# A change to a kernel

A Trainium2 kernel in Tile. Each change is traced through the code before it is run; then its result is given, and at the end why.

## The reference

~~~python
import math
import jax, jax.numpy as jnp
from jax import lax
import numpy as np
D_MODEL = 1024
BATCH = 1
SEQ = 1024
DEPTH = 2
DEC_BATCH = 1
DEC_SEQ = 32
PAST_LEN = 128
CHUNK = 64
N_A = DEPTH // 2
N_B = DEPTH - N_A
D_MIX = D_MODEL
CONV_W = 3
N_HEADS = 16
HEAD_DIM = D_MODEL // N_HEADS
D_ATT = N_HEADS * HEAD_DIM
D_FF = 2816
Q_BLOCK = 128
EPS = 1e-6
kernel_name = "yoco_shortconv_fox_convffn_step"
def _rmsnorm(x, g):
    xf = x.astype(jnp.float32)
    y = xf * lax.rsqrt(jnp.mean(xf * xf, axis=-1, keepdims=True) + EPS)
    return (y * g.astype(jnp.float32)).astype(x.dtype)
def _causal_dwconv(x, ctx, w):
    T = x.shape[1]
    xp = jnp.concatenate([ctx.astype(x.dtype), x], axis=1)
    y = xp[:, 0:T] * w[0]
    for i in range(1, CONV_W):
        y = y + xp[:, i:i + T] * w[i]
    return y, xp[:, T:]
def _mixer_a(h, ctx, w_in, conv_w, w_out):
    gb, gc, u = jnp.split(h @ w_in, 3, axis=-1)
    z, new_ctx = _causal_dwconv(gc * u, ctx, conv_w)
    return (gb * z) @ w_out, new_ctx
def _conv_ffn(h, ctx, w_up, conv_w, w_down):
    up = h @ w_up
    upc, new_ctx = _causal_dwconv(up, ctx, conv_w)
    g, v = jnp.split(upc, 2, axis=-1)
    return (jax.nn.silu(g) * v) @ w_down, new_ctx
def _fox_attend(q, k, v, cq, ck, qpos, kpos):
    s = jnp.einsum('bqhd,bkhd->bhqk', q, k).astype(jnp.float32) * (HEAD_DIM ** -0.5)
    s = s + jnp.swapaxes(cq, 1, 2)[..., :, None] - jnp.swapaxes(ck, 1, 2)[..., None, :]
    mask = kpos[None, :] <= qpos[:, None]
    s = jnp.where(mask, s, -jnp.inf)
    p = jax.nn.softmax(s, axis=-1)
    return jnp.einsum('bhqk,bkhd->bqhd', p.astype(v.dtype), v)
def _fox_mix(q, k_all, v_all, logf_all):
    B, T = q.shape[0], q.shape[1]
    Tk = k_all.shape[1]
    c = jnp.cumsum(logf_all.astype(jnp.float32), axis=1)
    cq = c[:, Tk - T:]
    kpos = jnp.arange(Tk)
    qpos = jnp.arange(Tk - T, Tk)
    if T % Q_BLOCK == 0:
        nb = T // Q_BLOCK
        qb = jnp.moveaxis(q.reshape(B, nb, Q_BLOCK, N_HEADS, HEAD_DIM), 1, 0)
        cqb = jnp.moveaxis(cq.reshape(B, nb, Q_BLOCK, N_HEADS), 1, 0)
        pb = qpos.reshape(nb, Q_BLOCK)
        ob = lax.map(lambda a: _fox_attend(a[0], k_all, v_all, a[1], c, a[2], kpos), (qb, cqb, pb))
        return jnp.moveaxis(ob, 0, 1).reshape(q.shape)
    return _fox_attend(q, k_all, v_all, cq, c, qpos, kpos)
def _trunk(x, sa, sf, past_k, past_v, past_logf,
           a_norm, w_a_in, a_conv_w, w_a_out, kv_norm, w_kv, b_f, b_norm, w_q, w_o,
           ffn_norm, w_ffn_up, ffn_conv_w, w_ffn_down, final_norm):
    B, T, _ = x.shape
    new_sa, new_sf = [], []
    k_new = v_new = logf_new = None
    k_all = v_all = logf_all = None
    for l in range(DEPTH):
        if l < N_A:
            y, st = _mixer_a(_rmsnorm(x, a_norm[l]), sa[l], w_a_in[l], a_conv_w[l], w_a_out[l])
            new_sa.append(st)
        else:
            j = l - N_A
            if j == 0:
                kvf = _rmsnorm(x, kv_norm) @ w_kv
                k_new = kvf[..., :D_ATT].reshape(B, T, N_HEADS, HEAD_DIM)
                v_new = kvf[..., D_ATT:2 * D_ATT].reshape(B, T, N_HEADS, HEAD_DIM)
                logf_new = jax.nn.log_sigmoid(kvf[..., 2 * D_ATT:].astype(jnp.float32)
                                              + b_f.astype(jnp.float32))
                if past_k is None:
                    k_all, v_all, logf_all = k_new, v_new, logf_new
                else:
                    k_all = jnp.concatenate([past_k.astype(k_new.dtype), k_new], axis=1)
                    v_all = jnp.concatenate([past_v.astype(v_new.dtype), v_new], axis=1)
                    logf_all = jnp.concatenate([past_logf.astype(jnp.float32), logf_new], axis=1)
            q = (_rmsnorm(x, b_norm[j]) @ w_q[j]).reshape(B, T, N_HEADS, HEAD_DIM)
            o = _fox_mix(q, k_all, v_all, logf_all)
            y = o.reshape(B, T, D_ATT) @ w_o[j]
        x = x + y
        f, st = _conv_ffn(_rmsnorm(x, ffn_norm[l]), sf[l], w_ffn_up[l], ffn_conv_w[l], w_ffn_down[l])
        new_sf.append(st)
        x = x + f
    return (_rmsnorm(x, final_norm), jnp.stack(new_sa), jnp.stack(new_sf),
            k_new, v_new, logf_new.astype(x.dtype))
def setup_inputs(seed: int = 0) -> dict:
    key = jax.random.key(seed)
    ks = jax.random.split(key, 24)
    f32 = jnp.float32
    nrm = lambda k, shape, s: jax.random.normal(k, shape, f32) * s
    gain = lambda k, shape: 1.0 + 0.01 * jax.random.normal(k, shape, f32)
    w_kv = nrm(ks[9], (D_MODEL, 2 * D_ATT + N_HEADS), D_MODEL ** -0.5)
    w_kv = w_kv.at[:, 2 * D_ATT:].multiply(0.1)
    return {
        "x_prompt": nrm(ks[0], (BATCH, SEQ, D_MODEL), 1.0),
        "x_sample": nrm(ks[1], (DEC_BATCH, DEC_SEQ, D_MODEL), 1.0),
        "state_conv_a": nrm(ks[2], (N_A, DEC_BATCH, CONV_W - 1, D_MIX), 1.0),
        "state_ffn_conv": nrm(ks[3], (DEPTH, DEC_BATCH, CONV_W - 1, 2 * D_FF), 1.0),
        "cache_k": nrm(ks[4], (DEC_BATCH, PAST_LEN, N_HEADS, HEAD_DIM), 1.0),
        "cache_v": nrm(ks[5], (DEC_BATCH, PAST_LEN, N_HEADS, HEAD_DIM), 1.0),
        "cache_logf": jax.nn.log_sigmoid(4.0 + 0.1 * jax.random.normal(ks[6], (DEC_BATCH, PAST_LEN, N_HEADS), f32)),
        "a_norm": gain(ks[7], (N_A, D_MODEL)),
        "w_a_in": nrm(ks[8], (N_A, D_MODEL, 3 * D_MIX), D_MODEL ** -0.5),
        "a_conv_w": nrm(ks[10], (N_A, CONV_W, D_MIX), CONV_W ** -0.5),
        "w_a_out": nrm(ks[11], (N_A, D_MIX, D_MODEL), D_MIX ** -0.5),
        "kv_norm": gain(ks[12], (D_MODEL,)),
        "w_kv": w_kv,
        "b_f": 4.0 + 0.1 * jax.random.normal(ks[13], (N_HEADS,), f32),
        "b_norm": gain(ks[14], (N_B, D_MODEL)),
        "w_q": nrm(ks[15], (N_B, D_MODEL, D_ATT), D_MODEL ** -0.5),
        "w_o": nrm(ks[16], (N_B, D_ATT, D_MODEL), D_ATT ** -0.5),
        "ffn_norm": gain(ks[17], (DEPTH, D_MODEL)),
        "w_ffn_up": nrm(ks[18], (DEPTH, D_MODEL, 2 * D_FF), D_MODEL ** -0.5),
        "ffn_conv_w": nrm(ks[19], (DEPTH, CONV_W, 2 * D_FF), CONV_W ** -0.5),
        "w_ffn_down": nrm(ks[20], (DEPTH, D_FF, D_MODEL), D_FF ** -0.5),
        "final_norm": gain(ks[21], (D_MODEL,)),
    }
def reference(x_prompt, x_sample, state_conv_a, state_ffn_conv, cache_k, cache_v, cache_logf,
              a_norm, w_a_in, a_conv_w, w_a_out, kv_norm, w_kv, b_f, b_norm, w_q, w_o,
              ffn_norm, w_ffn_up, ffn_conv_w, w_ffn_down, final_norm):
    weights = (a_norm, w_a_in, a_conv_w, w_a_out, kv_norm, w_kv, b_f, b_norm, w_q, w_o,
               ffn_norm, w_ffn_up, ffn_conv_w, w_ffn_down, final_norm)
    Bp = x_prompt.shape[0]
    sa0 = jnp.zeros((N_A, Bp, CONV_W - 1, D_MIX), x_prompt.dtype)
    sf0 = jnp.zeros((DEPTH, Bp, CONV_W - 1, 2 * D_FF), x_prompt.dtype)
    y_prompt, p_conv_a, p_ffn_conv, p_k, p_v, p_logf = _trunk(
        x_prompt, sa0, sf0, None, None, None, *weights)
    y_sample, s_conv_a, s_ffn_conv, s_k, s_v, s_logf = _trunk(
        x_sample, state_conv_a, state_ffn_conv, cache_k, cache_v, cache_logf, *weights)
    return (y_prompt, y_sample, p_conv_a, p_ffn_conv, p_k, p_v, p_logf,
            s_conv_a, s_ffn_conv, s_k, s_v, s_logf)
_drawn_inputs = setup_inputs
def setup_inputs(seed=0):
    import zlib
    import numpy as np
    out = dict(_drawn_inputs(seed))
    spreads = {}
    factors = {'cache_logf': 200.0,
     'a_norm': 3.829,
     'kv_norm': 157.76,
     'b_norm': 200.0,
     'ffn_norm': 26.765,
     'final_norm': 163.425,
     'cache_k': 29.063,
     'cache_v': 37.474}
    for name, (base, spread) in spreads.items():
        noise = np.random.default_rng([zlib.crc32(name.encode()), seed]).standard_normal(out[name].shape)
        drawn = base * np.exp(spread * noise) if base else spread * noise
        out[name] = __import__('jax').numpy.asarray(drawn.astype(out[name].dtype))
    for name, factor in factors.items():
        out[name] = (out[name] * factor).astype(out[name].dtype)
    return out
~~~

## The kernel

This version passes the check below. Parts that the changes do not touch are left out, as marked.

~~~python
from contextlib import ExitStack, contextmanager
from itertools import zip_longest
import numpy as np
import concourse.bass as bass
import concourse.bacc as bacc
import concourse.tile as tile
from concourse import mybir
from concourse.bass_utils import run_bass_kernel_spmd
from concourse.masks import make_identity
F32 = mybir.dt.float32
BF = mybir.dt.bfloat16
F32R = mybir.dt.float32r
AF = mybir.ActivationFunctionType
OP = mybir.AluOpType
D = 1024
SEQ = 1024
DEC = 32
# ... lines 18 to 20 left out
DFF = 2816
EPS = 1e-6
TT = SEQ + DEC
S0 = SEQ
PAD = 2
TC = TT + PAD
CA = ((0, 384), (384, 768), (768, TT))
LO, HI = slice(0, 64), slice(64, 128)
HALF = ((LO, HI), (HI, LO))
CH = ((0, 352), (352, 704), (704, TT))
HALVES = ((0, TT // 2), (TT // 2, TT))
HB = TT // 2
QB = HB // 2
SIDE = TT // 12
WID = TT + 2 * PAD
ENDS = tuple((i, i + TT // 4) for i in range(0, TT, TT // 4))
NK = D // 128
NF = DFF // 128
# ... lines 39 to 45 left out
WIDE = ''.join(t * n for t, (n, _) in BANKS.items())
AHEAD = 30
MATMULS = 6
def spread(c, before, less=0):
    cut = [(max(c[0], a), min(c[1], b), i) for i, (a, b) in enumerate(((0, SEQ), (SEQ, TT)), 1)]
    if not before:
        return [(slice(*c), slice(*c))]
    return [(slice(a, b), slice(a + i * before - less, b + i * before - less)) for a, b, i in cut if a < b]
class InOrder:
    def __init__(self, tc, engine):
        self.tc, self.engine = tc, engine
    def __getattr__(self, name):
        f = getattr(self.engine, name)
        return lambda *a, **k: self.tc.keep_in_program_order(f(*a, **k))
class Strict:
# ... lines 61 to 63 left out
    def __getattr__(self, name):
        return getattr(self.nc, name)
class Net:
    def __init__(self, ctx, tc, a):
# ... lines 68 to 71 left out
        self.sm = ctx.enter_context(tc.tile_pool(name="sm", bufs=2))
        self.dr = ctx.enter_context(tc.tile_pool(name="dr", bufs=1, space=bass.MemoryType.DRAM))
        self.wide = True
        self.turn = 0
        self.xd = [[self.dr.tile([128, HB], F32, name=f"xd{m}{i}") for i in range(2)] for m in range(NK)]
        self.last = []
        self.ready = []
        self.jobs, self.due, self.step = [], {}, 0
    @contextmanager
    def strict(self):
        nc, self.nc = self.nc, Strict(self.tc, self.nc)
        yield
# ... lines 84 to 103 stand in the diff
        return self.xp.tile(shape or [128, TT], dt, name=name, tag="x")
    def slot(self, name, shape=None, dt=F32, tag="slot", bufs=None):
        return self.ph.tile(shape or [128, TT], dt, name=name, tag=tag, **({"bufs": bufs} if bufs else {}))
    def temp(self, name):
        return self.slot(name, None, F32, *self.temps)
    @contextmanager
    def phase(self, bufs, temps=("slot", None), banks=BANKS):
        self.temps, self.banks, self.rtag = temps, banks, ("slot", None) if temps[0] == "slot" else ("rs", 1)
        with (self.tc.tile_pool(name="ph", bufs=bufs) as self.ph,
              self.tc.tile_pool(name="ps", bufs=1, space=bass.MemoryType.PSUM) as self.ps):
            yield
    def spilled(self, m):
        return zip(self.xd[m], (slice(*c) for c in HALVES))
# ... lines 117 to 119 left out
    def load(self, x, m):
        x[m] = self.keep(f"x{m}")
        for d, cs in self.spilled(m):
            self.nc.sync.dma_start(x[m][:, cs], d)
    def bank(self, tag):
        n, w = self.banks[tag]
        return self.ps.tile([128, w], F32, name="pb_" + tag, tag=tag, bufs=n)
    def dbank(self):
        if not self.wide or self.banks is UPBANKS:
            return self.bank("d")
        tag = WIDE[self.turn % len(WIDE)]
        self.turn += 1
        return self.bank(tag)
# ... lines 133 to 144 stand in the diff
        return t
    def consts(self):
        nc, a = self.nc, self.a
        self.gain = self.const("gain", a["gains"], [128, 6, NK])
        self.kq = self.cp.tile([128, 2, NK], F32, name="kq")
        nc.vector.tensor_copy(self.kq[:, 0], self.gain[:, 2])
        nc.vector.tensor_scalar(self.kq[:, 1], self.gain[:, 3], HD ** -0.5, None, op0=OP.mult)
        self.ident = self.cp.tile([128, 128], F32, name="ident")
        make_identity(nc, self.ident)
        self.ones = self.cp.tile([128, 128], F32, name="ones")
# ... lines 155 to 157 left out
    def staged(self, src, raw=None):
        nc = self.nc
        raw = raw or self.wp.tile([128, NK, 128], F32, name="wraw", bufs=1)
        nc.sync.dma_start(raw, src.rearrange("p (k c) -> p k c", c=128))
        h, l = (self.wp.tile([128, NK, 128], F32R, name=n, tag="w") for n in ("wh", "wl"))
        self.ready.append((h, l))
        yield
        self.nc.scalar.activation(h, raw, AF.Copy)
# ... lines 166 to 168 left out
    def weights(self, src, gain=None, keep=False, cuts=((0, 8),)):
        nc = self.nc
        raw = self.wp.tile([128, NK, 128], F32, name="wraw", bufs=1)
        src = src.rearrange("p (k c) -> p k c", c=128)
        for i, j in cuts:
            nc.sync.dma_start(raw[:, i:j], src[:, i:j])
        if gain is not None:
            n = 128 // len(gain)
            for i, g in enumerate(gain):
                cs = slice(i * n, (i + 1) * n)
                nc.gpsimd.tensor_mul(raw[:, :, cs], raw[:, :, cs], g[:, :, None].to_broadcast([128, NK, n]))
        h, l = (self.keep(n, [128, NK, 128], F32R) if keep else self.wp.tile([128, NK, 128], F32R, name=n, tag="w")
                for n in ("wh", "wl"))
        for i, j in cuts:
            nc.scalar.activation(h[:, i:j], raw[:, i:j], AF.Copy)
            nc.vector.tensor_sub(l[:, i:j], raw[:, i:j], h[:, i:j].bitcast(F32))
        return h, l
    def split(self, src, name, gain=None, keep=True, cuts=((slice(0, TT), slice(0, TT)),)):
        nc = self.nc
        h, l = ((self.keep if keep else self.slot)(name + i, dt=F32R) for i in "hl")
        for d, p in cuts:
            if gain is None:
                self.high = nc.scalar.activation(h[:, d], src[:, p], AF.Copy)
                nc.vector.tensor_sub(l[:, d], src[:, p], h[:, d].bitcast(F32))
            else:
                self.high = nc.scalar.activation(h[:, d], src[:, p], AF.Copy, scale=gain)
                nc.vector.scalar_tensor_tensor(l[:, d], src[:, p], gain, h[:, d].bitcast(F32),
                                               op0=OP.mult, op1=OP.subtract)
        return h, l
    def chain(self, ps, w, xs, c, ks=None):
# ... lines 199 to 205 left out
    def start(self, acc, fresh):
        self.acc, self.fresh, self.raws, self.rs = acc, fresh, [], None
    def outer(self, w, xs, cuts):
        ps = [self.dbank()[:, :c[1] - c[0]] for c in cuts]
        for k in range(NK):
            for t, c in zip(ps, cuts):
                self.chain(t, w, xs, c, range(k, k + 1))
        return ps
    def unit(self, src, xs, dst, before=0):
        nc = self.nc
        h, l = self.ready.pop(0) if self.ready else self.weights(src)
        w = [(h[:, k], l[:, k]) for k in range(NK)]
        if self.fresh:
            for t, c in zip(self.outer(w, xs, CH), CH):
                for p, d in spread(c, before):
                    nc.scalar.activation(dst[:, d], t[:, p.start - c[0]:p.stop - c[0]], AF.Copy)
            self.raws.append((dst, before))
# ... lines 223 to 226 left out
        for c in CH:
            ps = self.dbank()[:, :c[1] - c[0]]
            self.chain(ps, w, xs, c)
            for p, d in spread(c, before):
                nc.vector.tensor_mul(dst[:, d], ps[:, p.start - c[0]:p.stop - c[0]], self.rs[:, p])
    def settle(self):
        for r, c in self.rstd(self.acc):
            for t, before in self.raws:
                for p, d in spread(c, before):
# ... lines 236 to 245 left out
    def rstd(self, acc, cuts=CH):
        out = self.rs = self.slot("rstd", None, F32, *self.rtag)
        for c in cuts:
            for _ in self.rstd_steps(acc, out, c):
                pass
            yield out[:, slice(*c)], c
    def rstd_steps(self, acc, out, c, own=False):
        nc = self.nc
        cs, n = slice(*c), (c[1] - c[0]) // SIDE
        def bank():
            return self.bank(self.spare()) if own else self.dbank()
        ps = bank()[:SIDE, :n]
# ... lines 258 to 261 left out
        nc.scalar.activation(e, ps, AF.Sqrt, bias=self.epst[:SIDE], scale=1.0 / D)
        yield
        nc.vector.tensor_scalar(w, ps, -0.5 / D, -0.5 * EPS, op0=OP.mult, op1=OP.add)
# ... lines 265 to 267 left out
        nc.vector.scalar_tensor_tensor(r, e, 1.5, r, op0=OP.add, op1=OP.mult)
# ... lines 269 to 272 left out
        ps = bank()[:, :c[1] - c[0]]
        nc.tensor.matmul(ps, self.ones[:SIDE], dg.rearrange("p n c -> p (n c)"), start=True, stop=True)
        nc.scalar.activation(out[:, cs], ps, AF.Copy)
# ... lines 276 to 278 left out
    def tokenwise(self, weight, acts, x, scale, units=(), lag=False):
        g, hurry = len(acts), not units
        banks, wide = self.singles(self.spare()), self.singles()
        acc, out = self.keep("acc"), self.keep("rstd")
        def add(ps, m, c, cs):
            self.nc.vector.tensor_add(x[m][:, cs], x[m][:, cs], ps)
            self.at(1, self.square_add(x[m][:, cs], acc[:, cs], m, hurry))
            if not hurry:
                i = c[0] // HB
                self.nc.sync.dma_start(self.xd[m][i][:, c[0] - i * HB:c[1] - i * HB], x[m][:, cs])
        self.b = {n: [None] * (NK // 2) for n in ("11", "12", "21", "22", "t1", "t2", "t3", "t4")}
        for c in ENDS:
            cs, n = slice(*c), c[1] - c[0]
            early = [next(wide)[:, :n] for _ in range(NK)] if lag and c is ENDS[0] else []
            for m, ps in enumerate(early):
                self.chain(ps, weight(m), acts, c, range(g - 1))
            if c is ENDS[-1]:
                for i, u in enumerate(units):
# ... lines 297 to 306 stand in the diff
                self.tick()
                self.at(1, lambda ps=ps, m=m, c=c, cs=cs: add(ps, m, c, cs))
            steps = self.rstd_steps(acc, out, c, True)
            for k in range(3):
                self.at(3 + k, lambda f=steps: next(f))
            if c is ENDS[-1]:
# ... lines 313 to 319 stand in the diff
                f()
    def part(self, x, i, m):
        n = "21"[m < NK // 2] + "12"[i]
        def high():
            src = x[m][:, slice(*HALVES[i])]
            t = self.b[n][m % (NK // 2)] = (self.slot if n == "12" else self.keep)("b", [128, 2, HB], F32R)
            self.nc.scalar.activation(t[:, 0], src, AF.Copy)
        def low():
            t = self.b[n][m % (NK // 2)]
            self.nc.vector.tensor_sub(t[:, 1], x[m][:, slice(*HALVES[i])], t[:, 0].bitcast(F32))
        return high, low
    def normalise(self, x, gain):
        def one(m, c, r):
            xc = x[m][:, slice(*c)]
            self.nc.vector.scalar_tensor_tensor(xc, xc, self.gain[:, gain, m:m + 1], r, op0=OP.mult, op1=OP.mult)
        def f(c, r):
            return [lambda m=m: one(m, c, r) for m in range(NK)]
        return f
    def result(self, x):
        per = 2
        def some(m, c, r):
            nc, cs, n = self.nc, slice(*c), c[1] - c[0]
            y = self.keep("y", [128, per, n])
            for i in range(per):
                gain = self.gain[:, 5, m + i:m + i + 1]
                if c is ENDS[-1] and m + per < NK:
                    nc.vector.scalar_tensor_tensor(y[:, i], x[m + i][:, cs], gain, r, op0=OP.mult, op1=OP.mult)
                else:
                    nc.scalar.activation(y[:, i], x[m + i][:, cs], AF.Copy, scale=gain)
                    nc.gpsimd.tensor_mul(y[:, i], y[:, i], r)
            nc.sync.dma_start(self.a["o_y"][m:m + per, :, cs].rearrange("m p c -> p m c"), y)
        def f(c, r):
            return [lambda m=m: some(m, c, r) for m in range(0, NK, per)]
        return f
    def resident(self, units):
        ws = [self.weights(u, keep=i > 1) for i, u in enumerate(units)]
        return lambda m: [tuple(t[:, m % 2 * 4 + k] for t in ws[m // 2]) for k in range(4)]
    def halo(self, u, st):
        v = bass.AP(tensor=u.tensor, offset=u.offset, ap=[u.ap[0], [SEQ + PAD, 2], [1, PAD]])
        self.nc.gpsimd.tensor_copy(v, st.rearrange("p (a b) -> p a b", b=2))
    def tail(self, dst, u):
# ... lines 361 to 372 stand in the diff
    def down_steps(self, units, acts, x, done=None, lag=False):
        nc, g = self.nc, len(acts)
        tiles, early = {}, {}
        banks = self.singles() if lag else iter(self.dbank, None)
        def wt(i):
            if i // 8 not in tiles:
                tiles[i // 8] = self.weights(units[i // 8])
            h, l = tiles[i // 8]
            return h[:, i % 8], l[:, i % 8]
        def some(m, c, ks=None):
            ps = early.setdefault((m, c), None)
            if ps is None:
                ps = early[m, c] = next(banks)[:, :c[1] - c[0]]
            self.chain(ps, [wt(m * g + k) for k in range(g)], acts, c, ks)
# ... lines 387 to 390 left out
        for m in range(NK):
            for c in CH:
                ps = some(m, c, range(g - 1, g) if (m, c) in early else None)
# ... lines 394 to 397 left out
    def normed(self, x, name, gain, first=False):
        acc = (self.slot if first else self.keep)("acc")
        parts = {}
        def f(m, c=(0, TT)):
            if self.late_square(x[m], acc, m, c):
                return
            parts[m] = self.split(x[m], name, None if gain is None else self.gain[:, gain, m:m + 1],
                                  cuts=[(slice(*c),) * 2 for c in (CH if first and m == 0 else ((0, TT),))])
            if c[0] == 0 or m < NK - 1:
                with self.tc.issue_after(self.high.ins):
                    self.square_add(x[m], acc, m)()
        return f, acc, parts
    def late_square(self, x, acc, m, c):
# ... lines 411 to 417 stand in the diff
        orders = tuple(range(NK)), tuple(k + i for k in range(k2) for i in (0, k2))
# ... lines 419 to 447 stand in the diff
                    for q in range(2):
                        cq = slice(q * QB, (q + 1) * QB)
# ... lines 450 to 460 stand in the diff
                                              AF.Copy)
                else:
# ... lines 463 to 472 stand in the diff
        for j, m in enumerate(ms):
            for k, f in enumerate(self.part(x, 1, m)):
                self.at(1 + j + k, f)
    def cuts(self):
        a, n = HB + PAD, SEQ - HB - QB
        return ((slice(a, a + QB), 0, slice(0, QB)), (slice(a + QB, a + QB + n), 1, slice(0, n)),
                (slice(WID - DEC, WID), 1, slice(n, QB)))
    def pipeline(self, n, group, make, down, done):
        acts, pend = [], None
        first = n % group
        groups = [list(range(first))] if first else []
        groups += [list(range(i, i + group)) for i in range(first, n, group)]
        for gi, g in enumerate(groups):
            mine = []
            for j, i in enumerate(g):
                mine.append(make(i))
# ... lines 489 to 495 left out
    def convs(self, state, taps, n):
        t = self.slot("cv", [128, 11, n], F32, "cv", 1)
        st, cw, out = (t[:, i:j].rearrange("p i n -> p (i n)").rearrange("p (n i) -> p n i", n=n)
                       for i, j in ((0, 4), (4, 7), (7, 11)))
        self.nc.sync.dma_start(st, state)
        self.nc.sync.dma_start(cw, taps)
        return st, cw, out
    def mixer(self, x, parts, after):
        a, nc = self.a, self.nc
        xs = [parts[k] for k in range(NK)]
        st, cw, out = self.convs(a["st_a"], a["cw_a"], NK)
        def make(t):
            gc = self.slot("gc")
            self.unit(a["w_in"][NK + t], xs, gc)
            u = self.slot("u", [128, TC + PAD])
            self.unit(a["w_in"][2 * NK + t], xs, u, PAD)
            for p, d in spread((0, TT), PAD):
                nc.vector.tensor_mul(u[:, d], u[:, d], gc[:, p])
            self.halo(u, st[:, t])
            self.tail(out[:, t], u)
            y = self.conv(u, cw[:, t])
            gb = self.slot("gb")
            self.unit(a["w_in"][t], xs, gb)
            for p, d in spread((0, TT), PAD, PAD):
                nc.vector.tensor_mul(y[:, d], y[:, d], gb[:, p])
            return self.split(y, "act", keep=False, cuts=spread((0, TT), PAD, PAD))
        def down(gi, acts, after):
            units = a["w_out"][4 * gi:4 * gi + 4]
            if after:
                ws = self.resident(units)
                with self.strict():
                    self.tokenwise(ws, acts, x, after, self.first(0))
            else:
                self.down(units, acts, x)
        self.pipeline(NK, 4, make, down, after)
        nc.sync.dma_start(a["o_conv_a"], out)
    def block(self, src, i):
        t = self.slot("wr", [128, NK // 2, 128], F32, "wr", 5)
        self.nc.sync.dma_start(t, src.rearrange("p (k c) -> p k c", c=128)[:, i * 4:i * 4 + 4])
        return t
    def operand(self, src, keep=False):
        nc, shape = self.nc, [128, 2, NK // 2, 128]
        t = self.keep("wk", shape, F32R) if keep else self.wp.tile(shape, F32R, name="wb", tag="w")
        nc.scalar.activation(t[:, 0], src, AF.Copy)
        nc.vector.tensor_sub(t[:, 1], src, t[:, 0].bitcast(F32))
        return t
    def product(self, ps, w, b, begin=True, end=True):
        nc = self.nc
        for q in range(2):
            cs = slice(q * QB, (q + 1) * QB)
            for k, t in enumerate(b):
                for n, (i, j) in enumerate(((0, 0), (0, 1), (1, 0))):
# ... lines 548 to 595 stand in the diff
    def first(self, l):
# ... lines 597 to 642 stand in the diff
        if done:
            self.down(units, acts, x, done, True)
        else:
            ws = [self.operand(self.block(u, i), n % 2) for n, u in enumerate(units) for i in range(2)]
            with self.strict():
                self.tokenwise(lambda m: [(ws[m][:, 0, k], ws[m][:, 1, k]) for k in range(4)], acts, x,
                               self.result(x), lag=True)
        nc.sync.dma_start(a["o_conv_f"][l], out)
    def stream(self, units, acts):
        nc = self.nc
        for m in range(NK):
            if m % 2 == 0:
                w = self.operand(self.block(units[m // 4], m // 2 % 2))
            ws = [(w[:, 0, m % 2 * 2 + k], w[:, 1, m % 2 * 2 + k]) for k in range(2)]
            for i, d in enumerate(self.xd[m]):
                t = self.slot("xs", [128, HB], F32, "xs", 3)
                for q in range(2):
                    c = ENDS[2 * i + q]
                    ps = self.bank("d")[:, :QB]
                    self.chain(ps, ws, acts, c)
                    nc.scalar.activation(t[:, q * QB:(q + 1) * QB], ps, AF.Copy)
                    if q:
                        nc.gpsimd.dma_start(d, t, accum_op=OP.add)
                    yield
    def masks(self):
        nc = self.nc
        jp = self.keep("jp", [128, 128], mybir.dt.int32)
        nc.gpsimd.iota(jp, pattern=[[1, 128]], base=0, channel_multiplier=-1)
        self.mask = self.slot("mask", [128, SEQ], BF, "mask", 1)
        nc.vector.memset(self.mask, 0.0)
        nc.vector.tensor_scalar(self.mask[:, SEQ - 128:], jp, 0.0, NEG, op0=OP.is_gt, op1=OP.mult)
    def forget(self, xs):
        nc, a = self.nc, self.a
        H, nb, ls = HEADS, NK + 2, TT - SEQ
        raw = self.keep("wfr", [128, NK, H])
        nc.sync.dma_start(raw, a["w_f"])
        nc.vector.tensor_mul(raw, raw, self.gain[:, 2, :, None].to_broadcast([128, NK, H]))
        w = self.keep("wf", [128, NK, 48], F32R)
        nc.vector.memset(w.bitcast(F32), 0.0)
        nc.scalar.activation(w[:, :, 0:H], raw, AF.Copy)
        nc.vector.tensor_sub(w[:, :, 32:32 + H], raw, w[:, :, 0:H].bitcast(F32))
        bf = self.const("bf", a["b_f"], [128, H])
        tri = self.keep("tri", [128, 128])
        nc.vector.tensor_scalar(tri, self.mask[:, SEQ - 128:], 0.0, None, op0=OP.is_lt)
        nc.vector.tensor_add(tri, tri, self.ident)
        f, u, v, d, e, lf, base, c = (self.keep("f" + n, [128, nb, H]) for n in "zuvdelbc")
        nc.vector.memset(f, 0.0)
        z = self.keep("z", [H, TT])
        low = self.keep("zl", [H, TT])
        for t in CH:
            n = t[1] - t[0]
            ps = self.bank("s")
            for k, (xh, xl) in enumerate(xs):
                nc.tensor.matmul(ps[:48, :n], w[:, k], xh[:, t[0]:t[1]], start=(k == 0), stop=False)
                nc.tensor.matmul(ps[:48, :n], w[:, k], xl[:, t[0]:t[1]], start=False, stop=(k == NK - 1))
            nc.scalar.activation(low[:, t[0]:t[1]], ps[32:32 + H, :n], AF.Copy)
            nc.vector.tensor_add(z[:, t[0]:t[1]], ps[:H, :n], low[:, t[0]:t[1]])
            nc.vector.tensor_mul(z[:, t[0]:t[1]], z[:, t[0]:t[1]], self.rs[:H, t[0]:t[1]])
        yield
        ps = self.bank("s")[:, :nb * H].rearrange("p (b h) -> p b h", h=H)
        for b in range(NK + 1):
            n = min(128, TT - b * 128)
# ... lines 705 to 708 left out
        nc.vector.scalar_tensor_tensor(u, f, -1.0, f, op0=OP.mult, op1=OP.min)
        nc.scalar.activation(u, u, AF.Exp)
        nc.vector.tensor_scalar(v, u, 1.0, None, op0=OP.add)
        nc.vector.tensor_scalar(d, v, -1.0, None, op0=OP.add)
        nc.scalar.activation(v, v, AF.Ln)
        nc.vector.tensor_mul(v, v, u)
        nc.vector.tensor_scalar(e, d, 0.0, None, op0=OP.is_equal)
# ... lines 716 to 720 left out
        nc.vector.scalar_tensor_tensor(lf, f, 0.0, v, op0=OP.min, op1=OP.subtract)
        nc.sync.dma_start(a["o_f"][:SEQ].rearrange("(b p) h -> p b h", p=128), lf[:, :NK])
        nc.sync.dma_start(a["o_f"][SEQ:], lf[:ls, NK])
        run = self.keep("frun", [128, nb, H])
# ... lines 725 to 728 left out
        for _ in range(3):
            yield
        loc = self.bank("s")[:, :nb * H].rearrange("p (b h) -> p b h", h=H)
        tot = self.bank("s")[:, :nb * H].rearrange("p (b h) -> p b h", h=H)
# ... lines 733 to 739 left out
        ch = self.keep("ch", [128, nb, H], F32R)
        nc.scalar.activation(ch, c, AF.Copy)
        chf = ch.bitcast(F32)
        ek = self.keep("ekt", [128, nb, H, 4])
        eq = self.keep("eqt", [128, nb, H, 4])
        for t in (ek, eq):
            nc.gpsimd.memset(t, 1.0)
        nc.vector.tensor_scalar(ek[:, :, :, 0], chf, -1.0, None, op0=OP.mult)
# ... lines 748 to 752 left out
        for src, dst, old in ((ek, self.kb, self.cb), (eq, self.qb, None)):
            t = self.keep("er", [4 * H, TT])
            for b0 in range(0, NK + 1, 4):
                ps = self.bank("s")
# ... lines 757 to 784 left out
    def fill(self, s, t, c):
# ... lines 786 to 794 left out
        for n, src in (("kb", self.kb), ("qb", self.qb)):
# ... lines 796 to 800 left out
        ps = self.bank("d")
# ... lines 802 to 824 left out
    def soften(self, blocks, rows):
        nc = self.nc
        nb = len(blocks)
        st = self.sm.tile([128, 6], F32, name="st", bufs=6)
        for i, (ps, m, prob) in enumerate(blocks):
# ... lines 830 to 832 left out
        for i, (ps, m, prob) in enumerate(blocks):
# ... lines 834 to 836 left out
        for i, (ps, m, prob) in enumerate(blocks):
            nc.vector.tensor_scalar(prob, prob, st[:rows, 4 + i:5 + i], None, op0=OP.mult)
    def scores(self, s, j):
        nc = self.nc
        blocks = []
        for b in (2 * j, 2 * j + 1):
# ... lines 843 to 849 left out
            if j > 1 or b == 2 * j:
                slot, at = self.slot("prob", [128, SEQ], F32, "prob", 4), 0
# ... lines 852 to 914 left out
    def sample(self, heads, s):
# ... lines 916 to 928 left out
        ps = self.bank("d")
# ... lines 930 to 938 left out
        for i in range(2):
            dst = ob[:, i * DEC:(i + 1) * DEC]
# ... lines 941 to 950 left out
    def attend(self):
        pend = None
        for h in range(HEADS):
            yield h, 0.0
            s = self.heads[h]
            if h % 2 == 0:
                pair = self.cached(h // 2)
# ... lines 958 to 968 left out
        for cost in self.mix(*pend, self.acts[-1]):
            yield HEADS - 1, cost
    def gather(self, p, starts=None):
        nc = self.nc
        acts = [self.keep("act", dt=F32R) for _ in "hl"]
        for t, src in zip(acts, (self.oh, self.ol)):
# ... lines 975 to 982 left out
    def weave(self, main, total, fillers):
        head, at, n = None, 0.0, 0
        while True:
            with self.tc.high_priority(offset=AHEAD):
                h, cost = next(main, (None, 0.0))
            if h != head:
# ... lines 989 to 993 left out
                head, at, n = h, 0.0, 0
# ... lines 995 to 999 left out
    def attention(self, x, parts, after):
# ... lines 1001 to 1039 left out
        def outs():
            with self.tc.issue_after(self.last[-3].ins):
                acts = [self.gather(p) for p in range(4)]
# ... lines 1043 to 1068 left out
        for _ in zip_longest(first(), forget):
# ... lines 1070 to 1094 left out
    with net.phase(UPSLOTS, banks=UPBANKS):
# ... lines 1096 to 1104 left out
    with net.phase(UPSLOTS, banks=UPBANKS):
# ... lines 1106 to 1156 left out
def kernel(**inputs):
# ... lines 1158 to 1167 left out
    got = run_bass_kernel_spmd(nc, [arrays], core_ids=[0]).results[0]
# ... lines 1169 to 1185 left out
~~~

## The check

Each version is built for the chip and then run in the instruction-level simulator with its race detector on. The run must end, and the outputs must be finite and agree with the reference within bounds. A version can fail by a data race, a semaphore race, a deadlock, NaN or inf, wrong values, a read of memory that it has not written, or a refusal by the build. The simulator fills memory that was never written with NaN and refuses most reads of bytes that still belong to an earlier tile. Tile gives a tile its slot at its first write; tiles of one tag take their slots in the order in which the code first writes them, while other ready work may be reordered; a deadlock over slots is found when the kernel is built. The race detector takes semaphore waits and drains, with what follows from them, as order. Queue order serves between TensorE's matmuls and transposes, except in the row-tile case below; on another engine it does not order a compute instruction's write after an earlier compute instruction's read, whatever the distance. It also counts as data races, when nothing orders them, two engines on one PSUM bank and 32-partition quadrant, reads included; two matmuls from different row tiles of one tiling mode into one bank and quadrant; and two Pool instructions in which different Q7 cores both read or both write the same 16 partitions, the cores being counted from each operand's start partition. A wait on an engine's compute instruction covers its earlier compute instructions. Most reads of SBUF or PSUM bytes last written under another tensor's name are refused, padding included.

## Change 1, to the kernel above

~~~diff
--- before.py
+++ after.py
@@ -84,20 +84,23 @@
         self.nc = nc
     def at(self, steps, fn):
         self.due.setdefault(self.step + steps, []).append(fn)
-    def job(self, fn, cost=0.5, wait=0):
-        self.jobs.append((self.step + wait, cost, fn))
+    def job(self, fn, cost=0.5, wait=0, label=None):
+        self.jobs.append((self.step + wait, cost, fn, label))
+    def until(self, label):
+        while any(j[3] == label for j in self.jobs):
+            self.jobs.pop(0)[2]()
     def tick(self, room=1.0):
         self.step += 1
         for fn in self.due.pop(self.step, ()):
             fn()
         while self.jobs and room > 0 and self.jobs[0][0] <= self.step:
-            _, cost, fn = self.jobs.pop(0)
+            _, cost, fn, _ = self.jobs.pop(0)
             fn()
             room -= cost
     def finish(self):
         while self.due:
             self.tick(0)
-        for _, _, fn in self.jobs:
+        for _, _, fn, _ in self.jobs:
             fn()
         self.jobs = []
     def keep(self, name, shape=None, dt=F32):
@@ -133,12 +136,12 @@
     def spare(self):
         return "o" if "o" in self.banks else "d"
     def singles(self, but=()):
+        tags = [(t, w) for t, (n, w) in self.banks.items() if t not in but for _ in range(n)]
         while True:
-            for tag, (n, w) in self.banks.items():
-                for _ in range(0 if tag in but else n):
-                    t = self.bank(tag)
-                    for i in range(0, w, 512):
-                        yield t[:, i:i + 512]
+            for tag, w in tags[-1:] + tags[:-1]:
+                t = self.bank(tag)
+                for i in range(0, w, 512):
+                    yield t[:, i:i + 512]
     def const(self, name, src, shape):
         t = self.cp.tile(shape, F32, name=name)
         self.nc.sync.dma_start(t, src)
@@ -297,10 +300,10 @@
                     w = self.staged(u, self.keep("wr", [128, NK, 128]) if i else None)
                     next(w)
                     for k in range(2):
-                        self.at(3 + 2 * i + k, lambda w=w: next(w))
+                        self.at(3 + 3 * i + k, lambda w=w: next(w))
                 for m in range(2 if units else 0):
                     for k, f in enumerate(self.part(x, 0, m)):
-                        self.at(NK - 1 + m + k, f)
+                        self.at(NK - 2 + m + k, f)
             for m in range(NK):
                 ps = early[m] if early else next(banks)[:, :n]
                 self.chain(ps, weight(m), acts, c, range(g - 1, g) if early else None)
@@ -313,7 +316,9 @@
                 self.norm = scale(c, out[:, cs])
             else:
                 for f in scale(c, out[:, cs]):
-                    self.job(f, 0.45, 7)
+                    self.job(f, 0.45, 9 if c is ENDS[-2] and units else 7)
+        for fn in self.due.pop(self.step + 1):
+            fn()
         if hurry:
             self.finish()
             for f in self.norm:
@@ -361,12 +366,16 @@
         v = bass.AP(tensor=u.tensor, offset=u.offset + SEQ, ap=[u.ap[0], [PAD + DEC, 2], [1, PAD]])
         self.nc.gpsimd.tensor_copy(dst.rearrange("p (a b) -> p a b", b=2), v)
     def conv(self, u, w):
-        nc = self.nc
+        y = self.tap(u, w)
+        self.taps(y, u, w, 1)
+        self.taps(y, u, w, 2)
+        return y
+    def tap(self, u, w):
         y = self.slot("y", [128, TC])
-        nc.scalar.activation(y, u[:, 0:TC], AF.Copy, scale=w[:, 0:1])
-        nc.vector.scalar_tensor_tensor(y, u[:, 1:1 + TC], w[:, 1:2], y, op0=OP.mult, op1=OP.add)
-        nc.vector.scalar_tensor_tensor(y, u[:, 2:2 + TC], w[:, 2:3], y, op0=OP.mult, op1=OP.add)
+        self.nc.scalar.activation(y, u[:, 0:TC], AF.Copy, scale=w[:, 0:1])
         return y
+    def taps(self, y, u, w, i):
+        self.nc.vector.scalar_tensor_tensor(y, u[:, i:i + TC], w[:, i:i + 1], y, op0=OP.mult, op1=OP.add)
     def down(self, units, acts, x, done=None, lag=False):
         for _ in self.down_steps(units, acts, x, done, lag):
             pass
@@ -411,7 +420,7 @@
         if m == NK - 1 and c != (0, TT):
             self.square_add(x[:, c[0]:c[1]], acc[:, c[0]:c[1]], m)()
         return c[1] < TT
-    def begin(self, x):
+    def begin(self, x, early):
         k2, b = NK // 2, self.b
         us = [self.slot("u", [128, WID]) for _ in range(2)]
         one, two = (slice(*c) for c in HALVES)
@@ -419,29 +428,35 @@
         def sums(k):
             p, q, t = x[k], x[k + k2], self.slot("b", [128, 2, HB], F32R)
             b["t2"][k] = t
-            return (lambda: self.nc.vector.tensor_sub(p[:, one], p[:, two], p[:, one]),
-                    lambda: self.nc.vector.tensor_sub(p[:, two], q[:, two], p[:, two]),
-                    lambda: self.nc.vector.tensor_sub(q[:, two], q[:, two], p[:, one]),
-                    lambda: self.nc.scalar.activation(t[:, 0], q[:, two], AF.Copy),
-                    lambda: self.nc.vector.tensor_sub(t[:, 1], q[:, two], t[:, 0].bitcast(F32)),
-                    lambda: self.nc.gpsimd.tensor_sub(q[:, one], q[:, two], q[:, one]))
+            return ((0.66, lambda: self.nc.vector.tensor_sub(p[:, one], p[:, two], p[:, one])),
+                    (0, lambda: self.nc.gpsimd.tensor_sub(p[:, two], q[:, two], p[:, two])),
+                    (0, lambda: None),
+                    (0.66, lambda: self.nc.vector.tensor_sub(q[:, two], q[:, two], p[:, one])),
+                    (0, lambda: self.nc.scalar.activation(t[:, 0], q[:, two], AF.Copy)),
+                    (0, lambda: None),
+                    (0.7, lambda: self.nc.vector.tensor_sub(t[:, 1], q[:, two], t[:, 0].bitcast(F32))),
+                    (0, lambda: self.nc.gpsimd.tensor_sub(q[:, one], q[:, two], q[:, one])))
         def rest(n, k):
             src = {"t3": x[k][:, two], "t1": x[k][:, one], "t4": x[k + k2][:, one]}[n]
-            t = b[n][k] = (self.keep if n != "t3" or k < 2 else self.slot)("b", [128, 2, HB], F32R)
-            self.nc.scalar.activation(t[:, 0], src, AF.Copy)
-            self.nc.vector.tensor_sub(t[:, 1], src, t[:, 0].bitcast(F32))
+            def high():
+                t = b[n][k] = (self.keep if n != "t3" or k < 2 else self.slot)("b", [128, 2, HB], F32R)
+                self.nc.scalar.activation(t[:, 0], src, AF.Copy)
+            def low():
+                t = b[n][k]
+                (self.nc.gpsimd if n == "t4" else self.nc.vector).tensor_sub(t[:, 1], src, t[:, 0].bitcast(F32))
+            return (0, high), (0, lambda: None), (0 if n == "t4" else 0.7, low)
         for i in range(2):
             c = HALVES[i]
             ps = [self.bank("p").rearrange("p (q c) -> p q c", q=2) for _ in us]
             for n, m in enumerate(orders[i]):
                 if i == 0:
-                    if n + 2 < NK:
-                        for k, f in enumerate(self.part(x, 0, n + 2)):
+                    for j in range(n + 2 if n == 0 else n + 3, min(n + 4, NK)):
+                        for k, f in enumerate(self.part(x, 0, j)):
                             self.at(1 + k, f)
-                    if n >= 5:
-                        self.norms(x, orders[1][2 * n - 10:2 * n - 8])
-                elif n < 1:
-                    self.norms(x, orders[1][6:])
+                    if n >= 6:
+                        self.norms(x, orders[1][2 * n - 12:2 * n - 10])
+                elif n < 2:
+                    self.norms(x, orders[1][2 * n + 4:2 * n + 6])
                 t = b["21"[m < k2] + "12"[i]][m % k2]
                 for p, (h, l) in zip(ps, self.ready):
                     w = (h[:, m], l[:, m])
@@ -450,11 +465,11 @@
                         for z, (f, g) in enumerate(((0, 0), (0, 1), (1, 0))):
                             self.nc.tensor.matmul(p[:, q, :QB], w[f], t[:, g, cq], start=(n == 0 and z == 0),
                                                   stop=(n == NK - 1 and z == 2), skip_group_check=True)
-                self.tick(0.7)
-                if i and m >= k2:
-                    todo = sums(m - k2)
-                    for f, cost in zip(todo, (0.66, 0.66, 0.66, 0, 0.7, 0)):
-                        self.job(f, cost, 1)
+                if i and n == 5:
+                    next(early)
+                self.tick(0.4 if i == 0 or n < 2 else 0.7)
+                if i and n in (3, 5, 7):
+                    self.staggered(("t2", sums(k)) for k in ((0, 1) if n == 3 else (n // 2,)))
             for u, p in zip(us, ps):
                 if i == 0:
                     self.nc.scalar.activation(u[:, PAD:PAD + HB].rearrange("p (q c) -> p q c", q=2), p[:, :, :QB],
@@ -463,10 +478,13 @@
                     for d, q, s in self.cuts():
                         self.nc.scalar.activation(u[:, d], p[:, q, s], AF.Copy)
         self.ready = []
-        for n in ("t3", "t1", "t4"):
-            for k in range(k2):
-                self.job(lambda n=n, k=k: rest(n, k), 0.7)
+        self.early = early
+        self.staggered((n, rest(n, k)) for n in ("t3", "t1", "t4") for k in range(k2))
         return b, us
+    def staggered(self, todo):
+        todo = [(i + j, i, cost, f, n) for i, (n, seq) in enumerate(todo) for j, (cost, f) in enumerate(seq)]
+        for _, _, cost, f, n in sorted(todo, key=lambda t: t[:2]):
+            self.job(f, cost, label=n)
     def norms(self, x, ms):
         for m in ms:
             self.at(1, self.norm[m])
@@ -548,48 +566,55 @@
                     nc.tensor.matmul(ps[:, q, :QB], w[:, i, k], t[:, j, cs], start=(begin and k == 0 and n == 0),
                                      stop=(end and k == len(b) - 1 and n == 2), skip_group_check=True)
     def pair(self, top, low, b, us):
-        nc = self.nc
         u, v = (self.slot("u", [128, WID]) for _ in "uv")
         us += [u, v]
         mid = self.slot("mid", [128, HB], F32, "mid", 2)
         a11, a12, a21, a22 = self.block(top, 0), self.block(top, 1), self.block(low, 0), self.block(low, 1)
         s1, s2, s3 = (self.slot("ws", [128, NK // 2, 128], F32, "ws", 3) for _ in range(3))
+        banks, ops = {}, {}
         def two(t):
             return t.rearrange("p (q c) -> p q c", q=2)
-        def bank():
-            t = two(self.bank("p"))
-            return t, t[:, :, :QB]
         m, c11, u3 = two(mid), two(u[:, PAD:PAD + HB]), two(v[:, PAD:PAD + HB])
-        ps, p = bank()
-        self.product(ps, self.operand(a11), b["11"])
-        nc.scalar.activation(m, p, AF.Copy)
+        def operand(i, src, *sums):
+            def f():
+                for op, dst, x, y in sums:
+                    getattr(self.nc.gpsimd, "tensor_" + op)(dst, x, y)
+                ops[i] = self.operand(src)
+            return f
+        def product(i, bank, n, begin=True):
+            def f():
+                if begin:
+                    banks[bank] = two(self.bank("p"))
+                self.product(banks[bank], ops[i], b[n], begin=begin)
+            return f
+        def got(bank):
+            return banks[bank][:, :, :QB]
+        return (
+            (operand(0, a11), product(0, "p", "11"), lambda: self.nc.scalar.activation(m, got("p"), AF.Copy)),
+            (operand(1, s2, ("add", s1, a21, a22), ("sub", s2, s1, a11)), product(1, "q", "t2"),
+             lambda: self.nc.vector.tensor_add(m, m, got("q"))),
+            (operand(2, a12), product(2, "p", "21", False), lambda: self.nc.scalar.activation(c11, got("p"), AF.Copy)),
+            (operand(3, s3, ("sub", s3, a11, a21)), product(3, "q", "t3"),
+             lambda: self.nc.vector.tensor_add(u3, m, got("q"))),
+            (operand(4, s1), product(4, "r", "t1"), lambda: self.late(v, u3, got("r"))),
+            (operand(5, a22), product(5, "q", "t4"), lambda: self.nc.vector.tensor_sub(u3, u3, got("q"))),
+            (operand(6, s2, ("sub", s2, a12, s2)), product(6, "r", "22", False), lambda: self.late(u, m, got("r"))),
+        )
+    def first_pair(self, top, low, b, us):
+        todo = self.pair(top, low, b, us)
+        todo = [todo[i] for i in (0, 2, 1, 3, 4, 5, 6)]
+        for operand, _, _ in todo[:2]:
+            operand()
         yield
-        nc.gpsimd.tensor_add(s1, a21, a22)
-        nc.gpsimd.tensor_sub(s2, s1, a11)
-        qs, q = bank()
-        self.product(qs, self.operand(s2), b["t2"])
-        nc.vector.tensor_add(m, m, q)
-        yield
-        self.product(ps, self.operand(a12), b["21"], begin=False)
-        nc.scalar.activation(c11, p, AF.Copy)
-        yield
-        nc.gpsimd.tensor_sub(s3, a11, a21)
-        qs, q = bank()
-        self.product(qs, self.operand(s3), b["t3"])
-        nc.vector.tensor_add(u3, m, q)
-        yield
-        rs, r = bank()
-        self.product(rs, self.operand(s1), b["t1"])
-        self.late(v, u3, r)
-        yield
-        qs, q = bank()
-        self.product(qs, self.operand(a22), b["t4"])
-        nc.vector.tensor_sub(u3, u3, q)
-        yield
-        nc.gpsimd.tensor_sub(s2, a12, s2)
-        self.product(rs, self.operand(s2), b["22"], begin=False)
-        self.late(u, m, r)
-        yield
+        for i, (_, product, evict) in enumerate(todo):
+            if i in (2, 3, 4, 5):
+                self.until(("t2", "t3", "t1", "t4")[i - 2])
+            product()
+            self.tick(1.4)
+            if i + 2 < len(todo):
+                todo[i + 2][0]()
+            evict()
+            yield
     def late(self, dst, src, ps):
         for d, q, s in self.cuts():
             self.nc.vector.tensor_add(dst[:, d], src[:, q, s], ps[:, q, s])
@@ -597,46 +622,62 @@
         return [self.a["w_up"][l, i] for i in (0, NF)]
     def ffn(self, l, x, done):
         a, nc = self.a, self.nc
-        with self.strict():
-            b, us = self.begin(x)
+        later = []
         st, cw, out = self.convs(a["st_f"][l], a["cw_f"][l], 2 * NF)
-        def convolved(u, t):
-            self.halo(u, st[:, t])
-            self.tail(out[:, t], u)
-            return self.conv(u, cw[:, t])
-        def act(t, g, v):
-            g = convolved(g, t)
-            nc.scalar.activation(g, g, AF.Silu)
-            yield
-            v = convolved(v, NF + t)
-            yield
-            nc.vector.tensor_mul(v, v, g)
-            h = (self.slot if t % 2 else self.keep)("acth", dt=F32R)
-            low = self.slot("actl", dt=F32R)
-            for d, p in spread((0, TT), PAD, PAD):
-                nc.scalar.activation(h[:, d], v[:, p], AF.Copy)
-                nc.vector.tensor_sub(low[:, d], v[:, p], h[:, d].bitcast(F32))
-            acts.append((h, low))
+        def act(t, g, v, late=False):
+            y = {}
+            def taps(i, u, t):
+                self.halo(u, st[:, t])
+                self.tail(out[:, t], u)
+                y[i] = self.tap(u, cw[:, t])
+            def last():
+                self.nc.vector.tensor_mul(y[1], y[1], y[0])
+                h = (self.slot if t % 2 else self.keep)("acth", dt=F32R)
+                low = self.slot("actl", dt=F32R)
+                for d, p in spread((0, TT), PAD, PAD):
+                    self.nc.scalar.activation(h[:, d], y[1][:, p], AF.Copy)
+                    self.nc.vector.tensor_sub(low[:, d], y[1][:, p], h[:, d].bitcast(F32))
+                acts.append((h, low))
+            todo = ((1.0, lambda: taps(0, g, t)),
+                    (1.3, lambda: self.taps(y[0], g, cw[:, t], 1)),
+                    (1.3, lambda: self.taps(y[0], g, cw[:, t], 2)),
+                    (0.3, lambda: self.nc.scalar.activation(y[0], y[0], AF.Silu)),
+                    (1.0, lambda: taps(1, v, NF + t)),
+                    (1.3, lambda: self.taps(y[1], v, cw[:, NF + t], 1)),
+                    (1.3, lambda: self.taps(y[1], v, cw[:, NF + t], 2)),
+                    (2.5, last))
+            if late:
+                for i in (0, 4, 1, 2, 3, 5, 6, 7):
+                    self.job(todo[i][1], todo[i][0])
+            else:
+                for _, f in todo:
+                    f()
         acts = []
-        late = act(0, *us)
-        fill, n, at, many = iter(()), 0, 0, 4 * NK
         for t in range(1, NF):
+            if t == 1:
+                with self.strict():
+                    b, us = self.begin(x, self.first_pair(a["w_up"][l, 1], a["w_up"][l, NF + 1], self.b, later))
+                    act(0, *us, True)
+                    for _ in self.early:
+                        pass
+                act(1, *later)
+                fill, n, at, many = iter(()), 0, 0, 4 * NK
+                continue
             if t % 2 == 0 and t < NF - 2:
                 for _ in fill:
                     pass
+                while len(acts) < 2:
+                    self.tick(9)
                 fill, acts, n, at = self.stream(a["w_down"][l, t - 2:t], acts), [], many, -2
             us = []
-            for _ in self.pair(a["w_up"][l, t], a["w_up"][l, NF + t], b, us):
+            for todo in self.pair(a["w_up"][l, t], a["w_up"][l, NF + t], b, us):
+                for f in todo:
+                    f()
                 at += 1
                 while n and (many - n) * 12 < at * many:
                     n -= 1
                     next(fill, None)
-                if t == 1:
-                    self.tick(2.0)
-                    if at > 3:
-                        next(late, None)
-            for _ in act(t, *us):
-                pass
+            act(t, *us)
         for m in range(NK):
             self.load(x, m)
         units = a["w_down"][l, NF - 4:]
~~~

### Trace

1. The hunks, in order.
 - `job`, `until`, `tick`, `finish`: jobs gain a label, and `until` pops from the front until that label is gone.
 - `singles`: the PSUM bank order is rotated so the last tag comes first.
 - `tokenwise`: the staging of unit 1 moves to steps 6 and 7, and the parts of half 0 move one step earlier. The column-2 scaling waits 9 instead of 7, and the entries due at `self.step + 1` run at once.
 - `conv` is cut into `tap` and `taps`.
 - `begin`: takes a generator `early`. The sums move partly to Pool, ticks shrink to 0.4, and `t2`, `t3`, `t1`, `t4` become labelled, staggered jobs.
 - `pair` returns seven triples, and the new `first_pair` runs them in the order 0, 2, 1, 3, 4, 5, 6.
 - `ffn`: `act(0)` becomes eight queued jobs, `act(1)` runs directly, and a `while len(acts) < 2` stands before `stream`.

2. `singles`: does the rotation hand out a bank twice? `tags` lists each tag once per buffer, and every `t` still comes from `self.bank(tag)`, so Tile orders its reuse. The add of one column's last bank is issued before the next column's first chain, and it does not depend on that chain. No cycle shows here.

3. `tokenwise`, `self.due.pop(self.step + 1)`: could the key be missing? The last trip of the m loop does `self.at(1, ... add(...))` after its `tick`, so the key exists. The `square_add` that `add` queues lands in a fresh list under the same step, and the next `tick` runs it. The `rstd` steps stay at 3, 4, 5 after it. Closed.

4. Is column 2 scaled before half 1 is split? Counting one tick per m, column 2 ends at step 24, so its eight jobs are ready at 33. `begin` starts at step 32. With `tick(0.4)` and cost 0.45 each tick runs exactly one job, so m = 0..7 run at steps 33..40. `norms` is first called at n = 6 with step 38: part 0 high falls at 39, parts 4 and 1 at 40, 5 and 2 at 41, 6 and 3 at 42, 7 at 43. The jobs of m = 4 and m = 7 ran at 37 and 40. Every read follows its write. The last column's `rstd` is written at steps 35 to 37, before the norms at 39.

5. Parts of half 0: n = 0 queues 2 and 3 (high at 33, low at 34), and n = 1 queues 4 (34, 35). Part 2 is read at n = 2, after step 34, and part 4 at n = 4. For half 1, part 0 has its low at 40, before i = 1, n = 0 begins. The last low, m = 7, runs at step 44, the tick of n = 3, and the first `sums` are queued after that tick, so no source is overwritten before its split. Tile orders the Pool subtractions against VectorE and ScalarE through the tile accesses. Pool touches only SBUF here.

6. `first_pair`: are the banks right when triple 2 moves ahead of triple 1? Trip 0 does product 0 into "p" and copies it to `m`. Trip 1 accumulates product 2 on the same "p" and copies it to `c11`. Trip 2 opens "q" and adds it to `m`. `got("q")` is evaluated in each evict, before the next product replaces the entry. `s2` is written by operand 1 before operand 6 reads it, and `s1` before operand 4. The `until` calls create each `t2`, `t3`, `t1`, `t4` tile before its product. The order of the sums in `m` is kept.

7. Slots of "w", "wr" and "slot" around `next(early)`: the pool sizes are in lines left out, so no total can be formed. Operands 0 and 2 may wait for the `ready` weights, whose last matmuls at n = 6 and 7 need only parts already issued. No cycle follows from the printed lines.

8. `act(0, *us, True)` queues its jobs in the order 0, 4, 1, 2, 3, 5, 6, 7 with costs 1.0, 1.0, 1.3, 1.3, 0.3, 1.3, 1.3, 2.5. Only job 7, `last`, does `acts.append((h, low))`. The old code resumed `late` at `at` = 4, 5, 6, which finished it (two yields) before `act(1)`. Is `last` still run before `act(1, *later)`? The queue is followed by hand.
 - Within `begin`, the ticks of n = 4..7 (room 0.7) leave the last entry of k = 1 and all of k = 2 and k = 3 of `t2`.
 - Trip 0, room 1.4: the k = 2 jobs cost 0.66, 0.66, 0.7, then stop. Trip 1: the same for k = 3.
 - Trip 2: `until("t2")` takes the last entry; the tick takes two lows of 0.7 from `t3`.
 - Trip 3: `until("t3")` takes the other two; the tick takes two lows of `t1`.
 - Trip 4: `until("t1")` takes the last two. The tick runs the remaining `t4` entries at cost 0, then act jobs 0 and 4 (1.4 − 1.0 − 1.0 < 0).
 - Trip 5: `until("t4")` finds none. The tick runs jobs 1 and 2 (1.4 − 1.3 = 0.1, then below 0).
 - Trip 6: the tick runs jobs 3 and 5 (1.4 − 0.3 = 1.1, then −0.2).
 Jobs 6 and 7 remain queued when the generator ends.

9. Next comes `act(1, *later)` without `late`: its eight functions run at once, and `last` appends block 1 to an empty `acts`. At t = 2, `while len(acts) < 2: self.tick(9)` runs job 6 and job 7, so block 0 is appended second. `acts` is `[block 1, block 0]`.

10. Does anything restore the order? `self.stream(a["w_down"][l, t - 2:t], acts)` takes the list as it stands. In `stream`, `ws` is built for k = 0, 1 by position, and `self.chain(ps, ws, acts, c)` gets both lists with no index of the block. The weights' layout is not touched by the diff, and the old order was block 0, then block 1. Later pairs, from `act(t, *us)`, still come in order, so one fixed layout cannot suit both. The body of `chain` is left out, but `unit` and `outer` build their weights and operands in the same positional way.

11. The result: for channel blocks 0 and 1 of 22, each layer's down projection multiplies block 1's activations by block 0's weights and the reverse. All operands are written and ordered, so the numbers are finite, and the error enters `x` for every token.

12. The swap is certain on every schedule, because it is fixed in Python while the kernel is traced. The slot totals of step 7 remain a lesser, open risk of a deadlock. The forecast is a run that ends with outputs outside the bounds.

Verdict before the run: it gives wrong values (chance of passing: 7 in 100).

### Result

The version gave wrong values.

~~~text
output 0 (1, 1024, 1024): relative error 6.811e-01 (under 2e-2 is asked for); farthest at (0, 188, 53): -354.8239440917969 for 223.6452178955078
output 1 (1, 32, 1024): relative error 6.350e-01 (under 2e-2 is asked for); farthest at (0, 31, 305): -52.30095672607422 for 390.1634521484375
output 2 (1, 1, 2, 1024): relative error 8.364e-07 (under 2e-2 is asked for); farthest at (0, 0, 0, 289): -36.02039337158203 for -36.020484924316406
output 3 (2, 1, 2, 5632): relative error 4.124e-01 (under 2e-2 is asked for); farthest at (1, 0, 0, 4546): 7.945575714111328 for 66.16260528564453
output 4 (1, 1024, 16, 64): relative error 4.364e-01 (under 2e-2 is asked for); farthest at (0, 623, 2, 43): 282.2125549316406 for -165.04229736328125
output 5 (1, 1024, 16, 64): relative error 4.357e-01 (under 2e-2 is asked for); farthest at (0, 558, 3, 27): -297.00457763671875 for 136.62403869628906
output 6 (1, 1024, 16): relative error 4.488e-01 (under 2e-2 is asked for); farthest at (0, 959, 13): -18.106435775756836 for -47.4611701965332
output 7 (1, 1, 2, 1024): relative error 6.113e-07 (under 2e-2 is asked for); farthest at (0, 0, 1, 458): 26.668285369873047 for 26.66835594177246
output 8 (2, 1, 2, 5632): relative error 4.154e-01 (under 2e-2 is asked for); farthest at (1, 0, 1, 511): -50.44322967529297 for 17.971227645874023
output 9 (1, 32, 16, 64): relative error 4.281e-01 (under 2e-2 is asked for); farthest at (0, 19, 3, 34): 251.83323669433594 for -84.16748809814453
output 10 (1, 32, 16, 64): relative error 4.235e-01 (under 2e-2 is asked for); farthest at (0, 4, 6, 6): 173.06729125976562 for -178.22494506835938
output 11 (1, 32, 16): relative error 4.283e-01 (under 2e-2 is asked for); farthest at (0, 12, 12): -5.165307521820068 for -23.65639305114746
~~~

## Trying a fix

Steps 8 to 10 found it: block 0's queued `last` appends after block 1. Outputs 2 and 7, written before any `ffn`, agree near 1e-6; outputs 4 and 5, after layer 0's, miss by 4.364e-01 and 4.357e-01. The repair must place block 0 first whenever it finishes.

~~~diff
--- before.py
+++ after.py
@@ -638,5 +638,5 @@
                     self.nc.scalar.activation(h[:, d], y[1][:, p], AF.Copy)
                     self.nc.vector.tensor_sub(low[:, d], y[1][:, p], h[:, d].bitcast(F32))
-                acts.append((h, low))
+                acts.insert(0 if late else len(acts), (h, low))
             todo = ((1.0, lambda: taps(0, g, t)),
                     (1.3, lambda: self.taps(y[0], g, cw[:, t], 1)),
~~~

Only block 0 is made with `late`, so it takes place 0 whether it finishes before or after block 1; all others still append. The wait for two entries precedes `stream`, so both reach the same list. Tile allocations and first writes keep their order, so no new slot deadlock should arise; only the operands of the first `stream` change places. A smaller numerical fault hidden by the swap remains possible, but the printed sums hold. Chance of passing: 93 in 100.

The patched version passed the check.

The pass confirms that the order of two list entries was the whole of the failure; the patched version was not run on a chip. The patch cures the fault: the instructions stay in the same order, and the first `stream` of each `ffn` now reads block 0 with block 0's weights. It adds no ordering and gives up no part of the change. The pass does not prove each hunk alone. The printed lines show no second place to mend.

## Why change 1 failed

The rule comes from the code: `stream` pairs `acts` with the weights of `a["w_down"][l, t - 2:t]` by position, so the list must stand in block order. Before the change, `next(late, None)` at `at` 4, 5 and 6 finished block 0 before the direct `act` of block 1, which kept that order.

A chip would be harmed: the pairing is fixed while the program is traced.

The trace in hindsight. Steps 8 to 10 decided it, and recounting the costs trip by trip gives the same leftovers. The steps 33 to 44 of steps 4 and 5 also agree. One sentence of step 6 is false: the `until` calls do not create each tile. The `t2` tiles are made when `sums` is called, and, as step 8 counts, ticks run the first entries of `t3`, some of `t1` and all that is left of `t4`; `until` only pops from the front until its label is gone. Each operand is still written before its product. The result settles the doubt of steps 7 and 12: the version built and ran to its end, so the slots made no deadlock. Steps 7 and 10 rested partly on left-out lines, the pool sizes and the body of `chain`. The patched version keeps the slot demand of step 7 and also built and ran.

To carry over. When work that appends to a list is moved into a cost-limited job queue, count the queue's room to its end and check that the append still comes before the next direct append, or give each entry its place explicitly. A test on the list's length does not check its order.
